# A change to a kernel

A Trainium2 kernel in raw Bass. Each change is traced through the code before it is run; then its result is given, and at the end why.

## The inputs

From the reference program:

~~~python
D_MODEL = 1024
BATCH = 1
SEQ = 1024
DEPTH = 2
GRID_W = 64
CTX_LEN = 256
EPS = 1e-6
Q_BLOCK = 128
ROPE_THETA = 10000.0
F32 = jnp.float32
POOL_WINDOWS = (2, 4, 8, 16)
POOL_GROUP = D_MODEL // 8
POOL_WIDTH = POOL_GROUP * len(POOL_WINDOWS)
DIFF_HEADS = 4
DIFF_HEAD_DIM = 64
DIFF_V_DIM = 2 * DIFF_HEAD_DIM
DIFF_QK_WIDTH = DIFF_HEADS * 2 * DIFF_HEAD_DIM
DIFF_WIDTH = DIFF_HEADS * DIFF_V_DIM
AB_IN_WIDTH = POOL_WIDTH + 2 * DIFF_QK_WIDTH + DIFF_WIDTH
AB_OUT_WIDTH = POOL_WIDTH + DIFF_WIDTH
MLA_HEADS = 16
MLA_NOPE = 64
MLA_ROPE = 32
MLA_QK = MLA_NOPE + MLA_ROPE
MLA_V = 64
MLA_Q_RANK = 384
MLA_KV_RANK = 256
FFN_HIDDEN = -(-(8 * D_MODEL) // (3 * 256)) * 256
N_AB = (DEPTH + 1) // 2
N_MLA = DEPTH // 2
kernel_name = "hybrid_pool_diffattn_mla_prefix_dit"
~~~

The reference program's inputs, by name, type and shape:

~~~text
x: float32 [1, 1024, 1024]
c: float32 [1, 1024]
ctx: float32 [1, 256, 1024]
c_ctx: float32 [1024]
mod_w: float32 [2, 1024, 6144]
mod_b: float32 [2, 6144]
norm_mix_g: float32 [2, 1024]
norm_ffn_g: float32 [2, 1024]
ffn_w_gate: float32 [2, 1024, 2816]
ffn_w_up: float32 [2, 1024, 2816]
ffn_w_down: float32 [2, 2816, 1024]
ab_w_in: float32 [1, 1024, 2048]
ab_w_out: float32 [1, 1024, 1024]
pool_w: float32 [1, 4, 128, 128]
pool_scale: float32 [1, 512]
diff_q_norm_g: float32 [1, 64]
diff_k_norm_g: float32 [1, 64]
diff_lam_q1: float32 [1, 64]
diff_lam_k1: float32 [1, 64]
diff_lam_q2: float32 [1, 64]
diff_lam_k2: float32 [1, 64]
diff_subln_g: float32 [1, 128]
mla_w_dq: float32 [1, 1024, 384]
mla_q_lat_g: float32 [1, 384]
mla_w_uq: float32 [1, 384, 1536]
mla_w_dkv: float32 [1, 1024, 288]
mla_kv_lat_g: float32 [1, 256]
mla_w_ukv: float32 [1, 256, 2048]
mla_q_norm_g: float32 [1, 96]
mla_k_norm_g: float32 [1, 96]
mla_w_out: float32 [1, 1024, 1024]
~~~

## The kernel

This version passes the check below. Parts that the changes do not touch are left out, as marked.

~~~python
from contextlib import ExitStack
import numpy as np
import concourse.bass as bass
from concourse import mybir
F32 = mybir.dt.float32
F32R = mybir.dt.float32r
ALU = mybir.AluOpType
ACT = mybir.ActivationFunctionType
AX = mybir.AxisListType
D = 1024
KT = D // 128
LAT, CTX = 1024, 256
# ... lines 13 to 26 left out
BANK = 512
# ... lines 28 to 33 left out
    at = 0
# ... lines 35 to 43 left out
        self.slots, self.iters, self.n0, self.uses0 = slots, iters, stream.n, list(stream.uses)
# ... lines 45 to 55 left out
RING = 3
# ... lines 57 to 100 left out
    at = 0
    for sh, sl, mh, ml in pairs:
# ... lines 103 to 109 left out
def attention0(e, qs, ks, vs, P, p1, pt, o_sb, sq, tmp, ahi, alo, pooled, mixp, w_out):
# ... lines 111 to 114 left out
    with ExitStack() as ctx:
# ... lines 116 to 123 left out
        M0, CB, M1, TB, OB = 0, 2 * BANK, 2 * BANK + 2 * CTX, 5 * BANK, 7 * BANK
# ... lines 125 to 165 left out
        with nc.Block() as block:
# ... lines 167 to 296 left out
            def _(act):
# ... lines 298 to 329 left out
                def normed(h, p):
# ... lines 331 to 466 left out
    for at, a, n in POOL_SEGS:
# ... lines 468 to 563 left out
def heads1(e, cqh, cql, ckh, ckl, krt, ssb, spare):
# ... lines 565 to 572 left out
        at, taken = taken, taken + n
# ... lines 574 to 580 left out
    at = (TT + 1) * ROPE
    krot = e.squares[:, at:at + TT * ROPE].rearrange("p (t f) -> p t f", f=ROPE)
    with ExitStack() as ctx:
# ... lines 584 to 589 left out
        at = e.ahead_at + 16 * NQ
# ... lines 591 to 603 left out
        QB, KB, VBANK, TB = 0, 3 * BANK, (5 * BANK, 2 * BANK), 6 * BANK
        WORDER = (("q", 0), ("k", 0), ("q", 1), ("k", 1), ("q", 2), ("k", 2), ("k", 3))
        def raw(x):
# ... lines 607 to 884 left out
                    nc.vector.tensor_tensor(weight(x, 1), raw(x), weight(x, 0).bitcast(F32), ALU.subtract).then_inc(s["wlo"], 1)
# ... lines 886 to 987 left out
    for name, at, n, done in (("k1", 0, T, e.stage_k), ("q1", T, LAT, e.stage_q)):
        sp.dma_start(e.stage[0:QK1, at:at + n], e.scratch[name][bass.ds(h, 1), :, :].rearrange("o p t -> p (o t)")).then_inc(done, 16)
def attention1(e, oh, ol, residual, mixp, w_out, ring_at):
    nc, S = e.nc, e.scratch
    with ExitStack() as ctx:
# ... lines 993 to 998 left out
        raw, rec, whole = sb("a1_raw", [128, LAT], F32), sb("a1_recip", [64, LAT], F32), sb("a1_whole", [128, LAT], F32)
# ... lines 1000 to 1005 left out
        OB, XB = 4 * BANK, 6 * BANK
        KS, MAXES = TT, 20
        AUX = MAXES + 2
        UNITS = {0: range(0, 3), 1: range(3, 5), 2: range(5, 8), 3: range(8, 11), 4: range(11, 14), 5: range(14, 16), 6: range(16, 18),
# ... lines 1010 to 1324 left out
def partial(nc, out, pairs, k0, k1):
    n = len(pairs)
    for k in range(k0, k1):
        sh, sl, mh, ml = pairs[k]
# ... lines 1329 to 1331 left out
def mixer_ffn(e, name, stream, h, hi, lo, n_tok, w_out, w_ffn, layer, hidden, latents=None, out=None, mixp=None, split=0):
# ... lines 1333 to 1335 left out
    pairs = HT // 2
    which = 2 * layer + 1
    sg, hm, hh, hl = hidden
    slots = lambda at, count: [(at + x) % 3 for x in range(count)]
# ... lines 1340 to 1347 left out
    NJ, NA = len(jobs), KT
    UNITS = n * KT
    ST = 7 * BANK
    KV, KR, Q0 = 2, 2, 3
    with ExitStack() as ctx:
# ... lines 1353 to 1356 left out
        ROWS = 1 if latents else 2
# ... lines 1358 to 1387 left out
        if latents:
# ... lines 1389 to 1398 left out
            TB = 6 * BANK
# ... lines 1400 to 1407 left out
            def y(k, c):
                return whole[:, k % 4, 2 * (k // 4) + c, :]
# ... lines 1410 to 1429 left out
        def added(J):
            return J + 1 - sum(jj[1] == 0 for jj in jobs[:J + 1])
# ... lines 1432 to 1454 left out
        with nc.Block() as block:
            @block.sync
            def _(sp):
# ... lines 1458 to 1477 left out
                def load_pair(i, j, old, wait, p=mid):
                    sl, at = p.slots[j], i * 6 + 4 + j
# ... lines 1480 to 1518 left out
            def _(pool):
# ... lines 1520 to 1595 left out
                def third_low():
                    for k in range(4):
                        pool.wait_ge(s["thi"], 2 * k + 1)
                        nc.gpsimd.tensor_tensor(factor[:, k, 4, :], whole[:, k, 4, :], factor[:, k, 5, :].bitcast(F32), ALU.subtract)\
                          .then_inc(s["t3lo"], 1)
# ... lines 1601 to 1638 left out
            def _(pe):
                def norm_sums(d, x, tail):
                    if not tail:
                        pe.wait_ge(s["add"], added(NA - 1 if x == 0 else NJ - 1))
# ... lines 1643 to 1653 left out
                    last.then_inc(d["sum"], 1)
# ... lines 1655 to 1662 left out
                def normed(d, u):
                    pe.wait_ge(d["lo1" if u % 2 else "lo0"], u // 2 + 1)
# ... lines 1665 to 1694 left out
                def down(p, i, j, pair, between=None):
                    block_ready(e, pe, p, i, j + 1)
                    pe.wait_ge(s["lo"], pair * 2 * n + 2 * n)
                    sl = p.slots[j], p.slots[j + 1]
# ... lines 1699 to 1710 left out
                pe.wait_ge(s["res"], max(J for J in range(NJ) if J % 6 == 0) + 1)
# ... lines 1712 to 1833 left out
            def done(eng, p, i, j, at, c, sem_):
                if c < n - 1:
                    eng.wait_ge(s[sem_], at * (n - 1) + c + 1)
# ... lines 1837 to 1839 left out
            def _(act):
                def high(d, u):
# ... lines 1842 to 1846 left out
                    if not latents:
                        nc.scalar.activation(y(k, c), scaled_at[u % 3][:, 0:w], ACT.Identity, bias=shift).then_inc(d["nwhole"], 1)
                    elif u % 2:
                        if u >= 3:
                            act.wait_ge(d["lo1"], u // 2)
                        nc.scalar.activation(whole[:, 0:w], scaled_at[u % 3][:, 0:w], ACT.Identity, bias=shift).then_inc(d["nwhole"], 1)
                def root(d, x, tail):
                    y = part_tiles(x)
                    act.wait_ge(d["sum"], x + 1)
# ... lines 1856 to 1868 left out
                def conditions(x, of):
                    act.wait_ge(s["cond"], 32 * (x + 1))
                    for c in range(2):
                        nc.scalar.activation(of[c], of[c], ACT.Silu).then_inc(s["conds"], 1)
                def row(r):
                    if r >= ROWS:
                        act.wait_ge(s["vdone"], 2 * (r - ROWS + 1))
                    nc.scalar.dma_start(raw_row[r % ROWS], e.dram["mod_t"][own + r, :, :]).then_inc(vfull[r % ROWS], 16)
# ... lines 1877 to 1913 left out
                if latents:
                    conditions(1, cond2)
                    act.wait_ge(s["lo1"], UNITS // 2)
# ... lines 1917 to 2017 left out
            def _(dve):
# ... lines 2019 to 2022 left out
                def scaled(d, u):
# ... lines 2024 to 2027 left out
                    if u >= 3:
                        if latents or u % 2:
                            dve.wait_ge(d["nwhole" if (u - 3) % 2 else "lo0"], (u - 3) // 2 + 1)
                        if not latents:
                            dve.wait_ge(d["nwhole"], u - 2)
# ... lines 2033 to 2058 left out
                    nc.vector.tensor_tensor(total[:, a:a + w], total[:, a:a + w], sq[:, x % 2, 0:w], ALU.add).then_inc(s["add"], 1)
# ... lines 2060 to 2070 left out
                def row(r, cond):
                    dve.wait_ge(vfull[r % ROWS], 16 * (r // ROWS + 1))
                    dve.wait_ge(s["conds"], 2 if cond is cond1 else 4)
# ... lines 2074 to 2187 left out
                if not latents:
                    dve.wait_ge(s["nwhole"], UNITS)
                    dve.wait_ge(s["lo1"], UNITS // 2)
# ... lines 2191 to 2274 left out
                        nc.vector.tensor_tensor(tot[:, a:a + w], tot[:, a:a + w], part[:, a:a + w], ALU.add).then_inc(t["add"], 1)
# ... lines 2276 to 2294 left out
def layer0_rest(e, stream, h, hi, lo, w_out, w_ffn, latents, mixp, slots_at, hi_at, gated, split):
    nc, name, layer = e.nc, "l0", 0
    CTX_CHUNK, LATENT = CHUNKS[2], CHUNKS[:2]
    pairs = HT // 2
# ... lines 2299 to 2302 left out
    cmid = Piece(stream, at_slots(n0 + 4, 6), pairs - 1)
    cend = Piece(stream, at_slots(n0 + 64, 2), 1)
# ... lines 2305 to 2309 left out
    CB = 6 * pairs
    passes = [(2, 0), (1,)]
    jobs = [(P, m, c) for P, cs in enumerate(passes) for m in range(KT) for c in cs]
    NJ, NA = len(jobs), 2 * KT
# ... lines 2314 to 2316 left out
    OWN, BOTH, ROWS = 24, 24, 48
    IN_MIX, SHARED = 18, 40
    UNITS = 3 * KT
# ... lines 2320 to 2323 left out
    with ExitStack() as ctx:
# ... lines 2325 to 2329 left out
        whole_ = {key: piece_at(f"whole{key[0]}{key[1]}", z, 1) for key, z in index.items()}
# ... lines 2331 to 2337 left out
        scaled_in = {False: [whole_[k, x] for k, x in ((1, 5), (2, 4), (2, 5))],
# ... lines 2339 to 2347 left out
        wh, wl = (w[:].rearrange("p s (h f) -> p (s h) f", f=BANK) for w in (e.whi, e.wlo))
        tot, part = gated
        def hole(buf, f, c):
            return buf[:, 4 * f + 2 * c:4 * f + 2 * c + 2, LAT:T]
        quarter = {(f, c): hole(h, f, c) for f in range(2) for c in range(2)}
        def two(v):
# ... lines 2354 to 2360 stand in the diff
        sfull = [sem(f"{name}_sfull{y}") for y in range(2)]
        e.ahead = nc.alloc_sbuf_tensor_at("h1_qn", [128, 4, NQ1], F32, offset=e.ahead_at)
        t = {x: sem(f"{name}_t_{x}") for x in ("sq", "acc", "sum", "rms", "rstd", "bc", "tmp", "nhi", "nwhole", "lo0", "lo1", "back",
                                               "chunk", "lsq", "hi", "lo", "kr", "add", "lsum", "turn", "krt", "ss", "spill")}
# ... lines 2365 to 2370 left out
        TB = 6 * BANK
        def slot(pos):
            return (pos + 2) % 6
        def y(k, c):
            return k % 4, 2 * (k // 4) + c
        def ctx_block(q):
            return (cfirst, 0, q) if q < 4 else (cmid, (q - 4) // 6, (q - 4) % 6) if q < CB - 2 else (cend, 0, q - CB + 2)
        def ctx_slot(q):
            p, _, j = ctx_block(q)
            return p.slots[j]
        def ctx_arrived(eng, q):
            p, i, j = ctx_block(q)
            eng.wait_ge(e.raw_full[p.slots[j]], p.filled(i, j))
        def ctx_free(eng, q):
            if q < RING:
# ... lines 2386 to 2391 stand in the diff
            return 1 + 2 * (t_ % 2) if t_ < 2 else 4 + 6 * (t_ // 2 - 1) + (3, 5)[t_ % 2]
        def ctx_out(x, c):
            return e.ps[:, (2 + 2 * x + c) * BANK:(3 + 2 * x + c) * BANK]
        def ctx_turned(m):
# ... lines 2396 to 2400 left out
        def split_unit(u):
            return u < 2 * KT or u >= 2 * KT + 4
        def lat_lows(u):
            return sum(split_unit(v) for v in range(KT, u + 1))
# ... lines 2405 to 2407 left out
        def lchunk(x):
            return sum(not lfinal(z) for z in range(x + 1))
        def lbank(x):
            return (3 + x % 3) * BANK
        def ldone(eng, x):
            if lfinal(x):
                block_used(e, eng, latp, 0, ljobs[x][0])
            else:
                eng.wait_ge(t["chunk"], lchunk(x))
        def bank(J):
            return (J % 6) * BANK
        def mixed(eng, J):
            P, m, c = jobs[J]
            if c == passes[P][-1]:
                block_used(e, eng, mixp, 0, P * KT + m)
            else:
                eng.wait_ge(s["chunk"], sum(jj[2] != passes[jj[0]][-1] for jj in jobs[:J + 1]))
        def added(J):
            return J + 1 - sum(jj[1] == 0 for jj in jobs[:J + 1])
# ... lines 2427 to 2440 left out
        with nc.Block() as block:
            @block.sync
            def _(sp):
                free_at_start(sp, [(s["out"], 2 + NB), (s["down"], 1 + NB), (s["uadd"], 7), (s["uprod"], 4), (s["hi"], 4), (s["lo"], 4)])
                def tile(at):
                    return w_ffn[bass.ds(at, 1), :, :].rearrange("o p f -> p (o f)")
                def ctx_load(q):
                    p, i, j = ctx_block(q)
# ... lines 2449 to 2455 stand in the diff
                    sp.dma_start(e.raw[:, p.slots[j], :], tile(at)).then_inc(e.raw_full[p.slots[j]], 16)
                for c in range(2):
                    sp.dma_start(cond[c][:], e.dram["cond_row"][:, c * 1024:(c + 1) * 1024].broadcast_to([128, 1024])).then_inc(s["cond"], 16)
                for N in range(RING, 2 * KT):
                    load_block(e, sp, mixp, 0, N, w_out[N % KT, :, :])
# ... lines 2461 to 2467 stand in the diff
                    sp.dma_start(e.scratch["hc"][k, :, :], h[:, k, LAT:T]).then_inc(s["aside"], 16)
                sp.wait_ge(s["half"], 5)
                load(begin, 3, 3)
                for j, of in enumerate((8, 16, 17)):
# ... lines 2472 to 2483 left out
                for j, of in enumerate((11, 16)):
                    sp.wait_ge(s["half"], mid.iters * HALVES + of)
                    load(end, j, CB - 2 + j)
                e.clear_old(sp)
                sp.wait_ge(s["aside"], 16 * KT)
# ... lines 2489 to 2498 left out
                sp.wait_ge(e.split_done, latp.number(0, 5) + 1 + RING)
# ... lines 2500 to 2504 left out
            def _(pool):
                def add(J):
# ... lines 2507 to 2510 left out
                    x = added(J) - 1
# ... lines 2512 to 2516 left out
                for N in range(split, 2 * KT):
                    b = N - RING
                    if 0 <= b < KT:
                        add(2 * b)
                        add(2 * b + 1)
                    split_block(e, pool, mixp, 0, N, 1024)
                    if b >= KT:
# ... lines 2524 to 2542 stand in the diff
                    nc.gpsimd.tensor_tensor(y12, y12, whole_[k, 0][:, :], ALU.subtract).then_inc(s["tsum"], 1)
                    pool.wait_ge(s["tsum"], 4 * k + 2)
# ... lines 2545 to 2554 stand in the diff
                            pool.wait_ge(s["cuse"], CB - 2 + pos // 2)
                        elif 6 <= pos < 9:
                            pool.wait_ge(s["product"], pos - 5)
                        else:
                            if pos in (11, 16):
                                pool.wait_ge(s["cuse"], CB)
                            pool.wait_ge(s["product"], {11: 1, 12: 5, 13: 6, 14: 7, 15: 4, 16: 7, 17: 8}[pos])
                    elif pos < 6:
                        pool.wait_ge(s["product"], i * PRODUCTS + (pos + 9 - PRODUCTS))
                    elif pos in (10, 11):
                        pool.wait_ge(s["down"], i * NB + NB // 2 + 1)
                    elif pos in (15, 16):
# ... lines 2567 to 2580 left out
                def arrived(i, j, p):
                    pool.wait_ge(e.raw_full[p.slots[j]], p.filled(i - 1 if p is mid else 0, j))
                def weight_half(j, c, p):
                    return e.raw[:, p.slots[j], c * BANK:(c + 1) * BANK]
# ... lines 2585 to 2633 left out
                def low(u):
                    c, k = divmod(u, KT)
                    a, w = CHUNKS[c]
                    pool.wait_ge(t["nwhole"], u // 2 + 1)
                    nc.gpsimd.tensor_tensor(lo[:, k, a:a + w], twhole[:, 0:w], hi[:, k, a:a + w].bitcast(F32), ALU.subtract)\
                      .then_inc(t["lo1"], 1)
# ... lines 2640 to 2656 left out
            def _(pe):
                def norm_sums(d, x, tail):
                    if not tail:
                        pe.wait_ge(s["add"], added(NA - 1 if x == 0 else NJ - 1))
# ... lines 2661 to 2671 left out
                    last.then_inc(d["sum"], 1)
# ... lines 2673 to 2678 left out
                for J, (P, m, c) in enumerate(jobs):
# ... lines 2680 to 2684 left out
                    last = products(nc, e.ps[:, bank(J):bank(J) + w],
                                    weight_pairs(e, mixp.slots[P * KT + m], 128, lambda k: (hi[:, k, a:a + w], lo[:, k, a:a + w])))
                    last.then_inc(e.w_used if c == passes[P][-1] else s["chunk"], 1)
                    if P == 1 and m == 0:
# ... lines 2689 to 2710 stand in the diff
                        for z in range(2):
                            w = slice(z * BANK, z * BANK + BANK)
                            for n, (a, b) in enumerate(((chh, e.whi), (chh, e.wlo), (chl, e.whi))):
# ... lines 2714 to 2743 stand in the diff
                    first_, c_ = {1: (0, 0), 2: (4, 0), 3: (4, 1), 5: (0, 1)}.get(P, (None, None))
                    for k in range(4):
                        if first_ is not None:
                            mh, ml = (v[:, first_ + k, c_ * BANK:(c_ + 1) * BANK] for v in (hi, lo))
# ... lines 2748 to 2766 left out
                def turn_back():
                    pe.wait_ge(s["cev0"], 2)
                    pe.wait_ge(s["cev1"], 2)
                    for m in range(KT):
# ... lines 2771 to 2773 left out
                        last.then_inc(s["cturn"], 1)
                def gate_products(i, downs):
# ... lines 2776 to 2787 left out
                    else:
                        pe.wait_ge(s["cout"], KT)
# ... lines 2790 to 2801 left out
                pe.wait_ge(s["lo1"], 12)
# ... lines 2803 to 2818 left out
                def piece(p, j, c, at, done, k0, k1, normed):
                    a, w = CHUNKS[c]
                    pr = weight_pairs(e, p.slots[j], 128, lambda k: (hi[:, k, a:a + w], lo[:, k, a:a + w]))
                    for k in range(k0, k1):
                        if normed:
                            u = c * KT + k
                            pe.wait_ge(t["lo1" if u % 2 else "lo0"], u // 2 + 1)
# ... lines 2826 to 2868 left out
            def _(act):
                def root(d, x, tail):
                    z = part_tiles(x, tail)
                    act.wait_ge(d["sum"], x + 1)
# ... lines 2873 to 2877 left out
                def high(u):
# ... lines 2879 to 2884 left out
                    if u >= KT:
                        if u == KT:
                            act.wait_ge(s["vdone"], products_done(SHARED - 1))
                            act.wait_ge(s["summed"], ROWS - SHARED)
                        nc.scalar.activation(whole_[y(k, c)][:, :], of, ACT.Identity, bias=shift).then_inc(s["nwhole"], 1)
# ... lines 2890 to 2906 left out
                def shared_load(n):
                    if n < ROWS - SHARED:
                        nc.scalar.dma_start(shared_row[n % 2][:, :], e.dram["mod_t"][OWN + SHARED + n, :, :]).then_inc(sfull[n % 2], 16)
                def ctx_high(q):
                    if q >= CB:
                        return
                    ctx_arrived(act, q)
                    ctx_free(act, q)
                    nc.scalar.activation(e.whi[:, ctx_slot(q), :], e.raw[:, ctx_slot(q), :], ACT.Copy).then_inc(s["chi"], 1)
                def ctx_silu(t_):
                    act.wait_ge(s["cuse"], gate_block(t_) + 1)
                    if t_ >= 2:
                        act.wait_ge(s["cprod"], t_ - 1)
                    z = t_ % 2 * CTX
                    nc.scalar.activation(csg[:, z:z + CTX], e.ps[:, 0:CTX], ACT.Silu).then_inc(s["csilu"], 1)
                def ctx_hidden(t_):
                    act.wait_ge(s["cprod"], t_ + 1)
                    if t_ >= 2:
                        act.wait_ge(s["chlo"], t_ - 1)
                    z = t_ % 2 * CTX
                    nc.scalar.activation(chh[:, t_ % 2, :], chm[:, z:z + CTX], ACT.Copy).then_inc(s["chid"], 1)
# ... lines 2928 to 2932 left out
                for c in range(2):
                    nc.scalar.activation(cond[c][:], cond[c][:], ACT.Silu).then_inc(s["conds"], 1)
# ... lines 2935 to 2951 left out
                ctx_high(2)
# ... lines 2953 to 2963 left out
                def second_and_third(k):
                    act.wait_ge(s["tsum"], 4 * k + 4)
                    factor_high(factor_[k, 0][:, :], whole_[k, 3][:, :], "t2hi")
                    factor_high(factor_[k, 5][:, :], whole_[k, 4][:, :], "t3hi")
                def row_sum(n):
                    act.wait_ge(s["shared"], n + 1)
                    shared_load(n + 2)
                    nc.scalar.activation(sq[:, :], sq[:, :], ACT.Copy, accum_out=e.mod[:, 16 + OWN + SHARED + n, 0:1]).then_inc(s["summed"], 1)
                def later_rows(p, x):
                    upto = 4 * p + 2 * x
                    for r in range(IN_MIX + 4, SHARED):
# ... lines 2975 to 2977 left out
                for p in range(pairs):
                    q = 3 if p == 0 else 6 * p + 1
                    ctx_high(q)
                    latent_units(p, -1)
                    ctx_silu(2 * p)
                    if p:
                        ctx_high(q + 1)
                        latent_units(p, 0)
                        ctx_high(q + 2)
# ... lines 2987 to 2992 stand in the diff
                    ctx_hidden(2 * p)
                    latent_units(p, 2)
                    if p == pairs - 1:
                        second_and_third(2)
                    ctx_high(q + 2)
                    ctx_silu(2 * p + 1)
                    latent_units(p, 3)
                    if p == pairs - 2:
# ... lines 3001 to 3017 stand in the diff
                    act.wait_ge(s["t1lo"], k + 1)
                    factor_high(factor_[k, 1][:, :], whole_[k, 2][:, :], "t4hi")
                def first_part(i, idx):
                    act.wait_ge(s["product"], i * PRODUCTS + idx + 1)
# ... lines 3022 to 3037 left out
                def tail_high(u):
# ... lines 3039 to 3043 left out
                    if u % 2:
                        if u >= 3:
                            act.wait_ge(t["lo1"], u // 2)
                        nc.scalar.activation(twhole[:, 0:w], of, ACT.Identity, bias=shift).then_inc(t["nwhole"], 1)
# ... lines 3048 to 3087 left out
                for x in range(20):
                    tail_square(x)
                    if x == 3:
                        act.wait_ge(e.raw_full[0], latp.filled(0, 0))
                        act.wait_ge(s["product"], pairs * PRODUCTS)
                        nc.scalar.activation(e.whi[:, 0, :], e.raw[:, 0, :], ACT.Copy).then_inc(e.split_hi, 1)
# ... lines 3094 to 3110 left out
            def _(dve):
# ... lines 3112 to 3115 left out
                def scaled(u):
# ... lines 3117 to 3121 left out
                    elif u >= KT + 3:
                        dve.wait_ge(s["nwhole"], u - KT - 2)
# ... lines 3124 to 3137 left out
                def row_product(r, c):
                    if c == 0:
                        dve.wait_ge(vfull[r % 4], 16 * (r // 4 + 1))
                    done = products_done(r) - (2 - c if r < BOTH else 1)
                    dve.wait_ge(s["vdone"], done)
                    nc.vector.scalar_tensor_tensor(junk[:, :], raw_row[r % 4][:, :], 1.0, cond[c][:, :], ALU.mult, ALU.mult,
                                                   accum_out=e.mod[:, 16 + OWN + r, c:c + 1]).then_inc(s["vdone"], 1)
# ... lines 3145 to 3151 left out
                def gain_of(g, m, name_, w, count):
                    a = VEC[name_][0] + KT
                    v = e.vec[:, a:a + KT].rearrange("p (n o) -> p n o", o=1)
                    nc.vector.scalar_tensor_tensor(e.gain[:, g, :, 0:w], e.mod[:, m:m + KT, 0:w], 1.0,
# ... lines 3156 to 3162 stand in the diff
                    nc.vector.tensor_tensor(e.wlo[:, z, :], e.raw[:, z, :], e.whi[:, z, :].bitcast(F32), ALU.subtract).then_inc(s["clo"], 1)
                dve.wait_ge(s["conds"], 2)
                for J, (P, m, c) in enumerate(jobs):
                    residual(J)
                    if P == 0 and c == 0:
                        for r in (2 * m, 2 * m + 1):
                            row_product(r, 0)
                            row_product(r, 1)
                    if P == 1:
# ... lines 3172 to 3179 left out
                        if m < 2:
                            row_product(16 + m, 0)
                            row_product(16 + m, 1)
                        if m == 6:
                            ctx_low(0)
                add_bias(16 + OWN, 24 + OWN, 2, 1)
                ctx_low(1)
                ctx_low(2)
# ... lines 3188 to 3191 left out
                def second_low(k):
                    factor_low(factor_[k, 3][:, :], whole_[k, 3][:, :], factor_[k, 0][:, :], "t2lo", k)
                def third_low(k):
                    factor_low(factor_[k, 4][:, :], whole_[k, 4][:, :], factor_[k, 5][:, :], "t3lo", k)
                def gap(p, x):
                    if p < 7:
# ... lines 3198 to 3200 left out
                        if n < 2 * (BOTH - IN_MIX):
                            row_product(IN_MIX + n // 2, n % 2)
                        else:
                            row_product(n + 2 * IN_MIX - BOTH, 0)
                        if n == 27:
                            dve.wait_ge(s["vdone"], products_done(SHARED - 1))
                            dve.wait_ge(s["summed"], ROWS - SHARED)
# ... lines 3208 to 3211 left out
                    elif p < 9:
                        n = KT + (p - 7) * 8 + (0, 1, 2, 4, 5, 6)[x]
                        scaled(n)
                        if x in (2, 5):
# ... lines 3216 to 3223 stand in the diff
                    if t_ >= 2:
                        dve.wait_ge(s["chid"], t_ - 1)
                        dve.wait_ge(s["chlo"], t_ - 1)
                    z = t_ % 2 * CTX
                    nc.vector.tensor_tensor(chm[:, z:z + CTX], csg[:, z:z + CTX], e.ps[:, BANK:BANK + CTX], ALU.mult).then_inc(s["cprod"], 1)
                def hidden_low(t_):
                    dve.wait_ge(s["chid"], t_ + 1)
                    z = t_ % 2 * CTX
                    nc.vector.tensor_tensor(chl[:, t_ % 2, :], chm[:, z:z + CTX], chh[:, t_ % 2, :].bitcast(F32), ALU.subtract)\
                      .then_inc(s["chlo"], 1)
                for p in range(pairs):
                    q = 3 if p == 0 else 6 * p + 1
                    ctx_low(q)
                    gap(p, 0)
                    if p:
                        ctx_low(q + 1)
                        gap(p, 1)
                        ctx_low(q + 2)
# ... lines 3242 to 3247 left out
                    ctx_low(q + 1)
                    hidden_low(2 * p)
                    gap(p, 3)
                    ctx_low(q + 2)
                    gap(p, 4)
                    gated_tile(2 * p + 1)
# ... lines 3254 to 3264 stand in the diff
                                                   h[:, m, LAT:T], ALU.mult, ALU.add).then_inc(s["cout"], 1)
                for k in range(4):
                    factor_low(lo[:, k, BANK:2 * BANK], whole_[k, 1][:, :], hi[:, k, BANK:2 * BANK], "t1lo", k)
                for k in range(4):
                    factor_low(factor_[k, 2][:, :], whole_[k, 2][:, :], factor_[k, 1][:, :], "t4lo", k)
# ... lines 3270 to 3301 left out
                        nc.vector.tensor_tensor(hole(lo, f, c), quarter[f, c], hole(hi, f, c).bitcast(F32), ALU.subtract).then_inc(s["lo"], 1)
# ... lines 3303 to 3325 left out
                dve.wait_ge(s["aside"], 16 * KT)
# ... lines 3327 to 3332 left out
                def tail_scaled(u):
# ... lines 3334 to 3336 left out
                    if u >= 3:
                        dve.wait_ge(t["nwhole" if (u - 3) % 2 else "lo0"], (u - 3) // 2 + 1)
# ... lines 3339 to 3385 left out
                        nc.vector.tensor_tensor(tot[:, a:a + w], tot[:, a:a + w], part[:, a:a + w], ALU.add).then_inc(t["add"], 1)
# ... lines 3387 to 3411 left out
def front(e, hi, lo, x, qs, ks):
    nc, S = e.nc, e.scratch
    V, K, Q, U = V0, K0, Q0_, U0
    PEMODS, FIRST, MODS, LATER, RAW = 8, 8, 16, 24, 2
    H = HEADS0
    with ExitStack() as ctx:
        sb, sem = e.phase(ctx)
        base = -(-nc.sbuf_base // 32) * 32
        whi, wlo = sb("f_whi", [128, 8, 1024], F32R), sb("f_wlo", [128, 8, 1024], F32R)
        mraw = [nc.alloc_sbuf_tensor_at(f"f_mraw{y}", [128, 4, 1024], F32, offset=base + y * 32768 + 16384) for y in range(2)]
        raw = sb("f_raw", [128, RAW, 1024], F32)
# ... lines 3423 to 3427 left out
        at = -(-nc.sbuf_base // 32) * 32
# ... lines 3429 to 3455 left out
        UNITS = 3 * KT
# ... lines 3457 to 3469 left out
        def free(eng, i):
# ... lines 3471 to 3473 left out
            if p == V:
                eng.wait_ge(s["vcopy"], t + 1)
            elif p == U:
                eng.wait_ge(s["ut"], t + 1)
            else:
                eng.wait_ge(s["scaled"], group(p, t) + 1)
# ... lines 3480 to 3494 left out
        with nc.Block() as block:
            @block.sync
            def _(sp):
                def weights(N):
                    if N >= RAW:
                        sp.wait_ge(s["wlo"], N - RAW + 1)
                    sp.dma_start(raw[:, N % RAW, :], e.dram["w_in"][N, :, :]).then_inc(wfull[N % RAW], 16)
# ... lines 3502 to 3546 left out
                sp.wait_ge(s["sum"], 3)
                sp.dma_start(tab, e.dram["rope_tab0"]).then_inc(s["tab"], 16)
                sp.dma_start(gr, e.dram["rope_g0"]).then_inc(s["tab"], 16)
                for i, (p, t) in enumerate(SEQ0):
# ... lines 3551 to 3561 left out
                    if (p, t) == (U, 7):
                        sp.wait_ge(s["wlo"], 16)
# ... lines 3564 to 3577 left out
            def _(pool):
                def split(N):
                    pool.wait_ge(s["whi"], N + 1)
                    nc.gpsimd.tensor_tensor(wlo[:, wslot(N), :], raw[:, N % RAW, :], whi[:, wslot(N), :].bitcast(F32), ALU.subtract)\
                      .then_inc(s["wlo"], 1)
                def low(u):
                    c, k = divmod(u, KT)
                    a, w = CHUNKS[c]
                    pool.wait_ge(s["nwhole"], u // 2 + 1)
                    nc.gpsimd.tensor_tensor(lo[:, k, a:a + w], whole[:, 0:w], hi[:, k, a:a + w].bitcast(F32), ALU.subtract)\
                      .then_inc(s["lo1"], 1)
# ... lines 3589 to 3654 left out
            def _(pe):
# ... lines 3656 to 3661 left out
                def sums(c):
# ... lines 3663 to 3666 left out
                    last.then_inc(s["sum"], 1)
# ... lines 3668 to 3673 left out
                def tile(p, t, between=None):
# ... lines 3675 to 3680 left out
                    for k in range(KT):
                        if p == V and t in (0, 4, 8):
                            u = t // 4 * KT + k
                            pe.wait_ge(s["lo1" if u % 2 else "lo0"], u // 2 + 1)
                        if t == 0 and k % 2 == 0:
                            pe.wait_ge(s["wlo"], 4 * p + k // 2 + 1)
# ... lines 3687 to 3702 left out
                def unit(i):
                    h, c = divmod(i, 3)
                    a, w = CHUNKS[c]
                    if c == 0:
                        pe.wait_ge(s["wlo"], 12 + h + 1)
# ... lines 3708 to 3734 left out
            def _(act):
                def whigh(N):
# ... lines 3737 to 3743 left out
                    nc.scalar.activation(whi[:, wslot(N), :], raw[:, N % RAW, :], ACT.Copy).then_inc(s["whi"], 1)
# ... lines 3745 to 3747 left out
                def root(c):
                    y = part_tiles(c)
                    act.wait_ge(s["sum"], 3 if c else 1)
                    nc.scalar.activation(rms[:, y[0]:y[-1] + 1], e.ps[:, ST + y[0]:ST + y[-1] + 1], ACT.Sqrt,
                                         bias=e.eps[:, 0:1], scale=1.0 / D).then_inc(s["rms"], 1)
                def high(u):
# ... lines 3754 to 3758 left out
                    if u % 2:
                        if u >= 3:
                            act.wait_ge(s["lo1"], u // 2)
                        nc.scalar.activation(whole[:, 0:w], tmp[:, u % 3, 0:w], ACT.Identity, bias=shift).then_inc(s["nwhole"], 1)
# ... lines 3763 to 3798 left out
                def unit(i):
                    a, w = CHUNKS[i % 3]
                    act.wait_ge(s["proj"], place[U, i] + 1)
                    if i < 4:
                        act.wait_ge(s["lo0"], UNITS // 2)
                        act.wait_ge(s["lo1"], UNITS // 2)
# ... lines 3805 to 3878 left out
            def _(dve):
# ... lines 3880 to 3889 left out
                def scaled(u):
# ... lines 3891 to 3893 left out
                    if u >= 3:
                        dve.wait_ge(s["nwhole" if (u - 3) % 2 else "lo0"], (u - 3) // 2 + 1)
# ... lines 3896 to 4038 left out
def load_keys0(e, sp, kt, h, done, maps=(0, 1)):
# ... lines 4040 to 4044 left out
def load_queries0(e, sp, qt, h, done, maps=(0, 1)):
# ... lines 4046 to 4077 left out
        def rings(ctx, slots=4, width=1024, split=True):
# ... lines 4079 to 4107 left out
        at, size = nc.sbuf_top, 4 * LAT * Q_RANK // 128
# ... lines 4109 to 4257 left out
~~~

## The check

Each version is built for the chip and then run in the instruction-level simulator with its race detector on. The run must end, and the outputs must be finite and agree with the reference within bounds. A version can fail by a data race, a semaphore race, a deadlock, NaN or inf, wrong values, a read of memory that it has not written, or a refusal by the build. The simulator fills memory that was never written with NaN and refuses most reads of bytes that still belong to an earlier tile.

## Change 1, to the kernel above

~~~diff
--- before.py
+++ after.py
@@ -2354,7 +2354,7 @@
             return v.rearrange("p (a b) -> p a b", a=2)
         s = {x: sem(f"{name}_{x}") for x in ("chunk", "res", "sq", "add", "sum", "rms", "rstd", "bc", "tmp", "nhi", "nwhole", "lo0", "lo1",
                                               "vdone", "cond", "conds", "modb", "shared", "summed",
-                                              "chi", "clo", "cuse", "csilu", "cprod", "chid", "chlo", "cev0", "cev1", "cturn", "cout", "aside",
+                                              "chi", "clo", "cdlo", "cuse", "csilu", "cprod", "chid", "chlo", "cev0", "cev1", "cturn", "cout", "aside",
                                               "hi", "lo", "down", "out", "half_hi", "half", "wsum", "product", "first", "gadd", "gsilu",
                                               "uadd", "uprod", "tsum", "t2hi", "t2lo", "t3hi", "t3lo", "t1hi", "t1lo", "t4hi", "t4lo")}
         vfull = [sem(f"{name}_vfull{y}") for y in range(4)]
@@ -2386,6 +2386,12 @@
                 block_used(e, eng, mixp, 0, 2 * KT - RING + q)
             else:
                 eng.wait_ge(s["cuse"], q - RING + 1)
+        def down_block(q):
+            return q >= CB - 2 or q >= 4 and (q - 4) % 6 in (1, 2)
+        def lows(q):
+            return sum(down_block(z) == down_block(q) for z in range(q + 1))
+        def ctx_low_done(eng, q):
+            eng.wait_ge(s["cdlo" if down_block(q) else "clo"], lows(q))
         def gate_block(t_):
             return 2 * (t_ % 2) if t_ < 2 else 4 + 6 * (t_ // 2 - 1) + (0, 4)[t_ % 2]
         def up_block(t_):
@@ -2449,7 +2455,7 @@
                     if q < RING:
                         sp.wait_ge(e.split_done, mixp.number(0, 2 * KT - RING + q) + 1 + RING)
                     else:
-                        sp.wait_ge(s["clo"], q - RING + 1)
+                        ctx_low_done(sp, q - RING)
                     at = (0, 2, 1, 3)[j] if p is cfirst else 4 + 6 * i + (0, 2, 3, 4, 1, 5)[j] if p is cmid else CB - 2 + j
                     sp.dma_start(e.raw[:, p.slots[j], :], tile(at)).then_inc(e.raw_full[p.slots[j]], 16)
                 def load(p, j, at):
@@ -2461,7 +2467,7 @@
                 for q in range(CB):
                     ctx_load(q)
                 for j in range(3):
-                    sp.wait_ge(s["clo"], CB - 2 + j)
+                    ctx_low_done(sp, CB - RING + j)
                     load(begin, j, j)
                 sp.wait_ge(s["cout"], KT)
                 for k in range(KT):
@@ -2524,19 +2530,20 @@
                         add(KT + b)
                 for J in range(NJ - RING, NJ):
                     add(J)
-                pool.wait_ge(s["add"], added(NJ - 1))
-                pool.wait_ge(s["conds"], 2)
-                for n in range(ROWS - SHARED):
+                def row_product(n):
                     pool.wait_ge(sfull[n % 2], 16 * (n // 2 + 1))
                     pool.wait_ge(s["summed"], n)
                     nc.gpsimd.tensor_tensor(sq[:, :], shared_row[n % 2][:, :], cond[0][:, :], ALU.mult).then_inc(s["shared"], 1)
-                for u in range(KT, UNITS):
+                def ctx_low(q):
+                    pool.wait_ge(s["chi"], q + 1)
+                    z = ctx_slot(q)
+                    nc.gpsimd.tensor_tensor(e.wlo[:, z, :], e.raw[:, z, :], e.whi[:, z, :].bitcast(F32), ALU.subtract).then_inc(s["cdlo"], 1)
+                def latent_low(u):
                     c, k = unit(u)
                     a, w = CHUNKS[c]
-                    if split_unit(u):
-                        pool.wait_ge(s["nwhole"], u - KT + 1)
-                        nc.gpsimd.tensor_tensor(lo[:, k, a:a + w], whole_[y(k, c)][:, :], hi[:, k, a:a + w].bitcast(F32), ALU.subtract)\
-                          .then_inc(s["lo1"], 1)
+                    pool.wait_ge(s["nwhole"], u - KT + 1)
+                    nc.gpsimd.tensor_tensor(lo[:, k, a:a + w], whole_[y(k, c)][:, :], hi[:, k, a:a + w].bitcast(F32), ALU.subtract)\
+                      .then_inc(s["lo1"], 1)
                 def factor_sums(k):
                     y12, y21, y22, t3 = (whole_[k, z][:, :] for z in (1, 2, 3, 4))
                     nc.gpsimd.tensor_tensor(t3, y22, y12, ALU.subtract).then_inc(s["tsum"], 1)
@@ -2545,10 +2552,32 @@
                     nc.gpsimd.tensor_tensor(y22, y22, y12, ALU.subtract).then_inc(s["tsum"], 1)
                     pool.wait_ge(s["tsum"], 4 * k + 3)
                     nc.gpsimd.tensor_tensor(y21, y21, y22, ALU.subtract).then_inc(s["tsum"], 1)
-                pool.wait_ge(s["nwhole"], 2 * KT)
-                pool.wait_ge(s["lo1"], 12)
-                for k in range(4):
-                    factor_sums(k)
+                pool.wait_ge(s["add"], added(NJ - 1))
+                pool.wait_ge(s["conds"], 2)
+                for p in range(pairs):
+                    if p < 7:
+                        row_product(p)
+                        if p == 6:
+                            row_product(7)
+                    elif p == 7:
+                        for u in range(KT, KT + 4):
+                            latent_low(u)
+                    elif p == 9:
+                        pool.wait_ge(s["nwhole"], 2 * KT)
+                        pool.wait_ge(s["lo1"], 12)
+                        factor_sums(0)
+                    elif p == 10:
+                        factor_sums(1)
+                        factor_sums(2)
+                    ctx_low(6 * p + 5 - p // 10)
+                    ctx_low(6 * p + 6 - p // 10)
+                    if p == 7:
+                        for u in range(KT + 4, 2 * KT):
+                            latent_low(u)
+                    elif p == 8:
+                        for u in range(2 * KT + 4, UNITS):
+                            latent_low(u)
+                factor_sums(3)
                 def free(i, first_, pos):
                     if first_:
                         if pos < 4:
@@ -2689,22 +2718,22 @@
                         norm_sums(s, 0, False)
                     if P == 1 and m == 1:
                         norm_spread(s, 0, False)
-                def ctx_column(q, sl, at, normed=False):
-                    pe.wait_ge(s["clo"], q + 1)
+                def ctx_column(t_, up, sl, at, normed=False):
+                    pe.wait_ge(s["clo"], t_ * 2 + 1 + up)
                     pr = weight_pairs(e, sl, 128, lambda k: (hi[:, k, LAT:T], lo[:, k, LAT:T]))
                     for k in range(KT):
                         if normed:
                             pe.wait_ge(s["lo0"], k + 1)
                         last = partial(nc, e.ps[:, at:at + CTX], pr, k, k + 1)
                     last.then_inc(s["cuse"], 1)
-                def gate_tile(q, sl, t_, normed=False):
+                def gate_tile(sl, t_):
                     pe.wait_ge(s["csilu"], t_)
-                    ctx_column(q, sl, 0, normed)
-                def up_tile(q, sl, t_):
+                    ctx_column(t_, 0, sl, 0)
+                def up_tile(sl, t_):
                     pe.wait_ge(s["cprod"], t_)
-                    ctx_column(q, sl, BANK)
-                def ctx_down(q, sl, p, c, begins, ends):
-                    pe.wait_ge(s["clo"], q + 1)
+                    ctx_column(t_, 1, sl, BANK)
+                def ctx_down(sl, p, c, begins, ends):
+                    pe.wait_ge(s["cdlo"], p * 2 + 1 + c)
                     pe.wait_ge(s["chlo"], p * 2 + 2)
                     for x in range(2):
                         o, tok = ctx_out(x, c), slice(x * 128, x * 128 + 128)
@@ -2714,30 +2743,30 @@
                                 last = nc.tensor.matmul(o, a[:, z, tok], b[:, sl, w], start=begins and z == 0 and n == 0,
                                                         stop=ends and z == 1 and n == 2)
                     last.then_inc(s["cuse"], 1)
-                def later_pair(i, p, begins):
-                    sl, q = cmid.slots, i * 6 + 4
-                    gate_tile(q, sl[0], p * 2)
-                    ctx_down(q + 1, sl[1], p - 1, 0, begins, False)
-                    ctx_down(q + 2, sl[2], p - 1, 1, begins, False)
-                    up_tile(q + 3, sl[3], p * 2)
-                    gate_tile(q + 4, sl[4], p * 2 + 1)
-                    up_tile(q + 5, sl[5], p * 2 + 1)
+                def later_pair(p, before, begins):
+                    sl = cmid.slots
+                    gate_tile(sl[0], p * 2)
+                    ctx_down(sl[1], before, 0, begins, False)
+                    ctx_down(sl[2], before, 1, begins, False)
+                    up_tile(sl[3], p * 2)
+                    gate_tile(sl[4], p * 2 + 1)
+                    up_tile(sl[5], p * 2 + 1)
                 sl = cfirst.slots
                 pe.wait_ge(s["res"], NJ - 5)
-                ctx_column(0, sl[0], 0, True)
+                ctx_column(0, 0, sl[0], 0, True)
                 pe.wait_ge(s["tmp"], KT)
                 norm_sums(s, 1, False)
                 pe.wait_ge(s["res"], NJ - 4)
-                ctx_column(1, sl[1], BANK)
-                gate_tile(2, sl[2], 1)
+                ctx_column(0, 1, sl[1], BANK)
+                gate_tile(sl[2], 1)
                 norm_spread(s, 1, False)
-                up_tile(3, sl[3], 1)
+                up_tile(sl[3], 1)
                 pe.wait_ge(s["res"], NJ)
-                later_pair(0, 1, True)
+                later_pair(1, 0, True)
                 with each(pe, pairs - 2) as i:
-                    later_pair(i + 1, i + 2, False)
+                    later_pair(i + 2, i + 1, False)
                 for c in range(2):
-                    ctx_down(CB - 2 + c, cend.slots[c], pairs - 1, c, False, True)
+                    ctx_down(cend.slots[c], pairs - 1, c, False, True)
                 def product(i, pos, idx, P):
                     pe.wait_ge(s["half"], i * HALVES + pos + 1)
                     at = pbank[idx]
@@ -2987,6 +3016,8 @@
                         latent_units(p, 1)
                         q += 2
                     later_rows(p, 0)
+                    if p == 6:
+                        row_sum(6)
                     if p == pairs - 1:
                         second_and_third(1)
                     ctx_high(q + 1)
@@ -3001,17 +3032,14 @@
                         second_and_third(0)
                     later_rows(p, 1)
                     if p < 7:
-                        row_sum(p)
-                    if p == 6:
-                        row_sum(7)
+                        row_sum(p + p // 6)
                     ctx_high(q + 3)
                     ctx_hidden(2 * p + 1)
                     latent_units(p, 4)
-                    if p == pairs - 1:
-                        second_and_third(3)
                 for c in range(2):
                     act.wait_ge(s["cuse"], CB - 1 + c)
                     nc.scalar.activation(hole(plain, 1, c), two(ctx_out(1, c)), ACT.Copy).then_inc(s["cev1"], 1)
+                second_and_third(3)
                 for k in range(4):
                     factor_high(hi[:, k, BANK:2 * BANK], whole_[k, 1][:, :], "t1hi")
                 for k in range(4):
@@ -3156,7 +3184,7 @@
                                                    v.broadcast_to([128, KT, 2]) if w == 2 else v, ALU.add, ALU.mult).then_inc(s["modb"], 1)
                     dve.wait_ge(s["modb"], count)
                 def ctx_low(q):
-                    if q >= CB:
+                    if q >= CB or down_block(q):
                         return
                     dve.wait_ge(s["chi"], q + 1)
                     z = ctx_slot(q)
@@ -3216,8 +3244,8 @@
                             scaled(n + 1)
                     elif p == 10 and x in (1, 2):
                         second_low(x - 1)
-                    elif p == 10 and x in (4, 5):
-                        second_low(x - 2)
+                    elif p == 10 and x == 5:
+                        second_low(2)
                 def gated_tile(t_):
                     dve.wait_ge(s["cuse"], up_block(t_) + 1)
                     dve.wait_ge(s["csilu"], t_ + 1)
@@ -3254,11 +3282,13 @@
                     ctx_low(q + 3)
                     hidden_low(2 * p + 1)
                     gap(p, 5)
-                for k in range(4):
+                for k in range(3):
                     third_low(k)
                 for c in range(2):
                     dve.wait_ge(s["cuse"], CB - 1 + c)
                     nc.vector.tensor_copy(hole(plain, 0, c), two(ctx_out(0, c))).then_inc(s["cev0"], 1)
+                second_low(3)
+                third_low(3)
                 for m in range(KT):
                     dve.wait_ge(s["cturn"], m // 2 * 2 + 2)
                     nc.vector.scalar_tensor_tensor(h[:, m, LAT:T], e.ps[:, ctx_turned(m):ctx_turned(m) + CTX], e.mod[:, 40 + m, 1:2],
~~~

### Trace

1. The hunks, in order.
 - Semaphore `cdlo` is added.
 - `down_block`, `lows` and `ctx_low_done` are added.
 - SP `ctx_load` and the three `begin` loads wait through `ctx_low_done`.
 - Pool gains `row_product`, `ctx_low` and `latent_low`, interleaved over `p`. `factor_sums` is spread over p=9, p=10 and after the loop.
 - PE `ctx_column`, `ctx_down` and `later_pair` are re-indexed to `clo`/`cdlo`.
 - ACT: `row_sum(6)` moves earlier and `second_and_third(3)` moves after `cev1`.
 - DVE: `ctx_low` skips down blocks, `second_low(2)` moves to x=5, and `second_low(3)`/`third_low(3)` move after `cev0`.

2. Constants. FFN_HIDDEN = 11*256 = 2816, so HT=22, pairs=11 and CB=66. `down_block` holds for q=5,6,11,12,...,59,60 (20 blocks) and for 64,65: 22 down and 44 others. Pool calls `ctx_low(6 * p + 5 - p // 10)` and the next: p=0 gives 5,6; p=1 gives 11,12; p=9 gives 59,60; p=10 gives 64,65. That is every down block once, in rising order. DVE at pair p visits 6p+1 to 6p+6 and drops 6p+5 and 6p+6. The split is exact.

3. PE counts. `pe.wait_ge(s["clo"], t_ * 2 + 1 + up)`: t=0 gives 1,2 (q=0,1); t=1 gives 3,4 (q=2,3). t=2 gives 5 for q=4 and 6 for q=7, and lows(7) counts 0,1,2,3,4,7 = 6. t=3 gives 7,8 (q=8,9). t=21 gives 43,44, and q=63 is the 44th. For `cdlo`, `p * 2 + 1 + c`: `later_pair(1, 0, True)` waits 1,2 (q=5,6). Loop i=0 calls `later_pair(2, 1)` and waits 3,4 (q=11,12). Trip i=8 gives before=9, waits 19,20 (q=59,60). The tail has pairs-1=10, waits 21,22. The `chlo` wait p*2+2 takes the same number as before, since before = p-1. The counts agree.

4. SP. q=8 waits for q=5: cdlo>=1. q=10 waits for q=7: clo>=6. The final three wait for q=63 (clo 44), 64 (cdlo 21) and 65 (cdlo 22). The old wait `CB - 2 + j` named the same blocks. Each raw slot is therefore refilled only after its own subtraction completed.

5. Can Pool overwrite `e.wlo` while PE still reads the slot? Pool waits `chi >= q+1`. ACT issues that high only after `ctx_free`, `cuse >= q-2`, so block q-3 has been multiplied. For q=5 the former writer is DVE at q=2; PE waited clo>=3 before using it, then cuse 3, chi 6, Pool. The DVE-to-Pool write order is carried by that chain, and in the other direction likewise. The raw bytes Pool reads arrived before ACT's `ctx_arrived`. `clo` is incremented by DVE alone and `cdlo` by Pool alone, so no count has mixed sources. Operands are SBUF only, legal for GpSimd, which the Trainium skill bars from PSUM ("PSUM — Partial Sum Buffer").

6. Does the row product chain lock? `row_product(n)` waits summed>=n; `row_sum(n)` waits shared>=n+1. Pool p=0: product 0, then lows 5,6 (chi 7). ACT p=0 runs `row_sum(0)` after product 0 and then `ctx_high(6)`. Pool p=1: product 1 needs summed 1, already given. At p=6, Pool runs product 6 (summed 6, from ACT p=5), then product 7, which needs summed 7. ACT's `row_sum(6)` now stands before `ctx_high(40)`. To reach it ACT needs highs 37,38,39 with cuse 35,36,37, that is blocks 34,35,36 used; Pool did lows 35,36 at p=5. `row_sum(p + p // 6)` at p=6 is row_sum(7); at p<6 it is p. All eight run once in order. `sfull[1]` for n=7 comes from `shared_load(7)` in row_sum(5). No cycle.

7. DVE at n==27 waits summed>=8. The x at which that falls is in left-out lines, but row_sum(7) keeps its ACT place, and Pool's product 7 needs only row_sum(6), which is now earlier. The new order adds no dependence on DVE beyond the old.

8. Latent lows. Pool p=7 waits nwhole 1..4 before low(47). The unit assignment inside ACT's `latent_units` is left out. ACT would first be stopped by a missing block 47 at `ctx_high(50)`, cuse>=48, in pair 8. DVE scales units 8..11 in gaps 0..2 of pair 7, with ring waits on `nwhole` only from unit 11 on, so there is ample room. Lows 12..15 stand before low(53), whose lack would stop `ctx_high(56)`. Units 20..23 wait nwhole 13..16. `lo1` reaches 8+4=12 in the same unit order as before, and units 16..19 stay unsplit.

9. Factor sums. p=9 waits nwhole 16 and lo1 12 and then runs k=0 before low(59). Block 59 missing would stop ACT at `ctx_high(62)` in p=10, later than the units. ACT `second_and_third(0)` at p=9 needs tsum 4. k=1 and k=2 run before low(64): ACT's tsum 8 stands before `ctx_high(64)`, and tsum 12 stands after it and before `ctx_high(65)`. Were factor_sums(2) placed after low(65) this would lock; it stands before both lows. factor_sums(3) follows low(65), and ACT needs tsum 16 only after `cev1`, which needs cuse 66 and so cdlo 22. It closes. Buffers `whole_[2, 4]` and `whole_[1, 5]` also serve as scaled scratch; nwhole 16 covers the last read before t3 of k=2 is written.

10. Does `factor_high(hi..., whole_[k, 1], "t1hi")` see finished sums at k=3? `second_and_third(3)`, with its tsum>=16 wait, stands immediately above. That carries the order for `whole_[3, 2]` in the t4 step too.

11. DVE tail. second_low(0) and (1) at p=10 need t2hi 1,2: ACT gives the first in p=9 and the second after high(63), which precedes nothing DVE holds back at gap 2. second_low(2) at x=5 needs t2hi 3, given before high(65). third_low(0..2) need t3hi 3. second_low(3)/third_low(3) need ACT past cev1; ACT needs only cuse 66 and tsum 16, not DVE. PE `turn_back` needs cev0 and cev1, both issued before these. The `t2lo` and `t3lo` increments keep order 0..3. Factor placement is left out; the moved k=3 work is announced through the same semaphores.

12. The semaphore total grows by one; the `s` set stands at 54, with four `vfull` and two `sfull`. The skill's limit is 256. The full total cannot be formed, and growth is one.

13. Weighing. Every count matches its block, `clo` and `cdlo` each have one incrementing engine, and the Pool order has room at each cross wait. The riskiest new access is Pool's write of `e.wlo`, closed by `pool.wait_ge(s["chi"], q + 1)` behind ACT's `ctx_free`. The forecast is a pass, with leftover doubt in the unprinted latent unit and factor placement lines.

Verdict before the run: it passes the check (chance of passing: 86 in 100).

### Result

The version passed the check. It also gave the right result on a Trainium2 chip.

## Why change 1 passed

A near version deadlocked:

~~~text
DeadlockException: Deadlock detected!
simulate(): machine quiescent with 45 timeline(s) still parked — deadlock:
  core 0 I-10047: parked on SemWait { wait: SyncWait { sync_type: semaphore, id: 134, ant_name: Some("l0_cprod"), wait_mode: sem_ge_imm, wait_value: Some(14), wait_reg: None }, receive_overhead_ns: 4 }
  core 0 I-10921: parked on SemWait { wait: SyncWait { sync_type: semaphore, id: 128, ant_name: Some("l0_summed"), wait_mode: sem_ge_imm, wait_value: Some(8), wait_reg: None }, receive_overhead_ns: 7 }
[cut]
~~~

From that version to this one:

~~~diff
--- before.py
+++ after.py
@@ -2558,4 +2558,6 @@
                     if p < 7:
                         row_product(p)
+                        if p == 6:
+                            row_product(7)
                     elif p == 7:
                         for u in range(KT, KT + 4):
@@ -2570,7 +2572,5 @@
                     ctx_low(6 * p + 5 - p // 10)
                     ctx_low(6 * p + 6 - p // 10)
-                    if p == 6:
-                        row_product(7)
-                    elif p == 7:
+                    if p == 7:
                         for u in range(KT + 4, 2 * KT):
                             latent_low(u)
@@ -3017,4 +3017,6 @@
                         q += 2
                     later_rows(p, 0)
+                    if p == 6:
+                        row_sum(6)
                     if p == pairs - 1:
                         second_and_third(1)
@@ -3031,9 +3033,7 @@
                     later_rows(p, 1)
                     if p < 7:
-                        row_sum(p)
+                        row_sum(p + p // 6)
                     ctx_high(q + 3)
                     ctx_hidden(2 * p + 1)
-                    if p == 6:
-                        row_sum(7)
                     latent_units(p, 4)
                 for c in range(2):
~~~

The tight place is pair 6. DVE stops in a gap at `dve.wait_ge(s["summed"], ROWS - SHARED)`, value 8, and only `row_sum(7)` makes it 8.

In the near version ACT ran `row_sum(7)` after `ctx_hidden(2 * p + 1)`. That call is `ctx_hidden(13)`, which waits `cprod` 14. DVE raises `cprod` to 14 only in `gated_tile(13)`. The message shows both sides: I-10047 parked on `l0_cprod` 14, likely ACT, and I-10921 on `l0_summed` 8, likely DVE. Since ACT had already passed `ctx_hidden(12)` with `cprod` 13, the DVE stop lies between `gated_tile(12)` and `gated_tile(13)`.

Here `row_sum(p + p // 6)` runs `row_sum(7)` before `ctx_high(42)` and `ctx_hidden(13)`. Its input must come early too: Pool issues `row_product(7)` before `ctx_low(41)` and `ctx_low(42)`. Behind `ctx_low(42)` it would wait `chi` 43, which ACT gives only after that `row_sum(7)`. `row_product(7)` waits `summed` 7, supplied by `row_sum(6)` before `ctx_high(40)`. In the kernel before the change, Pool ran all eight products first and ACT ran both sums before `ctx_high(q + 3)`.

The deciding rule comes from the code: each engine's in-order waits must form no cycle. The message confirms it.

The trace in hindsight. The forecast was right. Steps 6 and 7 decided it: product 7 needs only `row_sum(6)`, now earlier, and `row_sum(7)` keeps its ACT place. Neither step followed the pair that actually binds, `ctx_hidden(13)` waiting `cprod` 14 against DVE's `summed` 8, so the margin was not shown.

Step 2 slips at the two ends: DVE's loop starts at block 3 for p=0, and at p=10 it drops 64 and 65 through `down_block` and 66 through `q >= CB`, not just 6p+5 and 6p+6. The split it concludes is still exact. Step 7 rested on left-out lines for the gap index, step 8 for `latent_units` and part of `scaled`, step 11 for factor placement. The near message narrows the gap to between `gated_tile(12)` and `gated_tile(13)`. The passing run settles the order doubts of steps 8 and 11 for the simulator, and the chip gave the right result.

To carry over. When work is interleaved into another engine's loop, check each consumer's wait against everything that now stands before the producer on its own queue, and place the whole alternating chain (here sum 6, product 7, sum 7) ahead of the first wait that the stalled consumer must satisfy.
